# A change to a kernel

A Trainium2 kernel in raw Bass. Each change is traced through the code before it is run; then its result is given, and at the end why.

## The inputs

From the reference program:

~~~python
D_MODEL = 1024
BATCH = 1
SEQ = 512
DEPTH = 2
N_A_LAYERS = DEPTH // 2
N_B_LAYERS = DEPTH - N_A_LAYERS
EPS = 1e-6
A_HEADS = 8
A_DK = 128
A_DV = 256
A_QK_W = A_HEADS * A_DK
A_V_W = A_HEADS * A_DV
A_CONV_CH = 2 * A_QK_W + A_V_W
A_IN_W = A_CONV_CH + A_V_W + 2 * A_HEADS
CONV_W = 4
CHUNK = 64
B_Q_HEADS = 32
B_KV_HEADS = 4
B_GROUP = B_Q_HEADS // B_KV_HEADS
B_HD = 64
B_W = B_Q_HEADS * B_HD
B_KV_W = B_KV_HEADS * B_HD
WINDOW = 128
BLOCK = 128
N_BUCKETS = 32
MAX_DIST = 128
N_MIXERS = 2
POOL_WINDOWS = (2, 4, 8, 16)
N_POOL_GROUPS = len(POOL_WINDOWS)
POOL_GROUP_DIM = D_MODEL // N_POOL_GROUPS
CONV_KERNEL = 31
D_FF = ((8 * D_MODEL // 3 + 255) // 256) * 256
RMS_EPS = 1e-6
LN_EPS = 1e-5
FFN_RESIDUAL_WEIGHT = 0.5
N_POOL_LAYERS = len(range(0, DEPTH, N_MIXERS))
N_CONV_LAYERS = len(range(1, DEPTH, N_MIXERS))
_drawn_inputs = setup_inputs
def setup_inputs(seed=0):
    out = dict(first_inputs(seed))
    for name, value in second_inputs(seed + 1).items():
        if name != "x":
            out[name + "_2"] = value
    return out
def setup_inputs(seed=0):
    import zlib
    import numpy as np
    out = dict(_drawn_inputs(seed))
    spreads = {}
    factors = {'a_norm': 2.756,
     'a_o_gain': 4.891,
     'kv_norm': 8.0,
     'k_gain': 8.0,
     'b_norm': 8.0,
     'b_q_gain': 8.0,
     'b_sinks': 64.0,
     'pool_b_2': 200.0,
     'conv_b_pw1_2': 200.0,
     'conv_b_dw_2': 200.0,
     'conv_ln_b_2': 200.0,
     'conv_b_pw2_2': 200.0,
     'norm_g_2': 8.0,
     'ffn_w_in_2': 4.272,
     'ffn_w_out_2': 4.262,
     'pool_w_2': 2.956,
     'pool_scale_2': 32.184,
     'conv_w_pw1_2': 35.339,
     'conv_w_dw_2': 35.662,
     'conv_ln_g_2': 64.0,
     'conv_w_pw2_2': 26.998}
    for name, (base, spread) in spreads.items():
        noise = np.random.default_rng([zlib.crc32(name.encode()), seed]).standard_normal(out[name].shape)
        drawn = base * np.exp(spread * noise) if base else spread * noise
        out[name] = __import__('jax').numpy.asarray(drawn.astype(out[name].dtype))
    for name, factor in factors.items():
        out[name] = (out[name] * factor).astype(out[name].dtype)
    return out
~~~

## The kernel

This version passes the check below. Parts that the changes do not touch are left out, as marked.

~~~python
import math
from contextlib import ExitStack
import numpy as np
import concourse.bass as bass
from concourse import mybir
F32 = mybir.dt.float32
F32R = mybir.dt.float32r
ACT = mybir.ActivationFunctionType
ALU = mybir.AluOpType
P = 128
D = 1024
T = 512
# ... lines 13 to 23 left out
FF = 2816
FF_STEPS = FF // 256
HT = T // 2
PLAIN = 2
# ... lines 28 to 34 left out
BK = 32
# ... lines 36 to 42 left out
FF_TILES = "II" + "IIO" * (FF_STEPS - 1) + "O"
# ... lines 44 to 61 left out
def weight_slot(t):
    f = sum(t > first + 4 for first in T_FF)
    if f and t < T_FF[f - 1] + 2 + 3 * (FF_STEPS - 1):
# ... lines 65 to 77 left out
class Marks:
    def __init__(self, sem, names):
        self.sem, self.names = sem, names
        self.n, self.pos, self.next = len(names), {x: k for k, x in enumerate(names)}, 0
        assert len(self.pos) == self.n
    def begin(self, eng, done=0):
        if done < self.n:
            eng.sem_inc(self.sem, self.n - done)
# ... lines 86 to 90 left out
    def wait(self, eng, name, i=0):
        eng.wait_ge(self.sem, i * self.n + (self.n + self.pos[name] + 1))
    def before(self, eng, name, i=0):
        eng.wait_ge(self.sem, i * self.n + (self.pos[name] + 1))
# ... lines 95 to 117 left out
def build(nc, x, a_norm, a_w_in, a_conv, a_A_log, a_dt_bias, a_o_gain, a_w_out, kv_norm, w_kv,
# ... lines 119 to 122 left out
    with ctx:
        def sb(name, shape, dt=F32, into=ctx):
            return into.enter_context(nc.sbuf_tensor(name, shape, dt))
        def sem(name):
            return ctx.enter_context(nc.semaphore(name))
# ... lines 128 to 231 left out
        mix_s1, mix_s2 = (x[:].rearrange("p (k n) -> p k n", n=P) for x in (n_sum, n_rb))
# ... lines 233 to 257 left out
        raw_loaded = [sem("raw_loaded0"), sem("raw_loaded1")]
        hi_done = sem("hi_done")
        lo_done = sem("lo_done")
# ... lines 261 to 298 left out
        def load(sp, t, src, i=None, period=0):
            sp.wait_ge(lo_done, at(lambda u: u - 2 + SPLIT_CREDIT + 1, t, i, period))
            n = 1024 if len(src.shape) == 3 and src.shape[1] == 2 else 256
            dst = w_raw[:, t % 2].rearrange("p (k n) -> p k n", n=n)
            sp.dma_start(dst, src).then_inc(raw_loaded[t % 2], 16)
        def round_tile(act, t, i=None, period=0):
            act.wait_ge(raw_loaded[t % 2], at(lambda u: 16 * (u // 2 + 1), t, i, period))
            if t >= 2 or i is not None:
                act.wait_ge(chunk_done, at(lambda u: chunks_before(u - 1) + CHUNK_CREDIT, t, i, period))
            nc.scalar.activation(w_hi[:, weight_slot(t)], w_raw[:, t % 2], ACT.Copy).then_inc(hi_done, 1)
        def split_tile(dve, t, i=None, period=0):
            dve.wait_ge(hi_done, at(lambda u: u + 1, t, i, period))
            nc.vector.tensor_tensor(w_lo[:, weight_slot(t)], w_raw[:, t % 2], w_hi[:, weight_slot(t)].bitcast(F32),
                                    ALU.subtract).then_inc(lo_done, 1)
        def arriving(pe, h_from, wh, wl, banks, read=None, behind={}):
            for k in range(KC):
                pe.wait_ge(h_ready, h_from + k + 1)
                for c in range(2):
# ... lines 317 to 322 left out
                    elif c == 1 and read is not None:
# ... lines 324 to 333 left out
        def pe_tile(pe, t, i=None, period=0, h_from=None, all_free=False, between=None, read=None, behind={}):
            kind, slot = TILES[t], weight_slot(t)
            pe.wait_ge(lo_done, at(lambda u: u + 1 + SPLIT_CREDIT, t, i, period))
# ... lines 337 to 374 left out
        def wait_chunk(eng, t, c, i=None, period=0):
            eng.wait_ge(chunk_done, at(chunks_before, t, i, period) + (c + 1 + CHUNK_CREDIT))
        def out_added(eng, t, n):
            eng.wait_ge(out_free, out_before(t) + n + 1 + OUT_CREDIT)
        def in_all_free(eng, t, i=None, period=0):
            eng.wait_ge(in_free, at(in_before, t, i, period) + IN_CREDIT)
        def out_all_free(eng, t, i=None, period=0):
            eng.wait_ge(out_free, at(out_before, t, i, period) + OUT_CREDIT)
        def act_squares(act, m, ready, src=None):
            for n in range(KC):
# ... lines 385 to 387 left out
                elif m and n == 1:
                    act.wait_ge(stat_ready, m)
                elif m:
                    act.wait_ge(sum_ready, 7 * m)
                nc.scalar.activation(n_sq[:, n % 2], (xT if src is None else src)[:, n], ACT.Square).then_inc(sq_ready, 1)
        def pe_warm(n, bank):
            for _ in range(n):
                nc.tensor.matmul(ps[:, bank], ones[:], level_mask[:, 0:4], start=True, stop=True)
        def pe_sums(pe, m, t, bank=6, warm=0):
# ... lines 397 to 401 left out
            else:
                pe.wait_ge(total_ready, TOTALED.index(m) + 1)
# ... lines 404 to 419 left out
        def pe_spread(pe, m):
            pe.wait_ge(wide_ready, SPREAD.index(m) + 1)
# ... lines 422 to 425 left out
        def act_root(act, m, e=0, bank=6):
            nc.scalar.activation(table_junk[:], eps[:, 0:1], ACT.Sqrt).then_inc(junk_ready, 1)
            act.wait_ge(stat_ready, m + 1)
            if m:
                act.wait_ge(inv_ready, ROOTED.index(m))
# ... lines 431 to 438 left out
        def dve_inverse(dve, m):
            dve.wait_ge(root_ready, ROOTED.index(m) + 1)
# ... lines 441 to 443 left out
        def dve_widen(dve, m):
            dve_inverse(dve, m)
            dve.wait_ge(inv_ready, ROOTED.index(m) + 1)
# ... lines 447 to 449 left out
        def dve_copied(dve, m):
            dve.wait_ge(bcast_ready, SPREAD.index(m) + 1)
            nc.vector.tensor_copy(n_rstd[:], ps[:, 7]).then_inc(rstd_ready, 1)
            dve.wait_ge(rstd_ready, COPIED.index(m) + 1)
        def dve_rstd(dve, m, copied=False, meanwhile=None):
# ... lines 455 to 462 left out
            else:
                dve.wait_ge(bcast_ready, SPREAD.index(m) + 1)
        def dve_h(dve, m, q, gain, prev_tile=None):
            rstd = n_rstd[:] if m in COPIED else ps[:, 7]
            for n in range(KC + 1):
# ... lines 468 to 477 left out
                if n >= 1:
                    dve.wait_ge(h_hi_ready, 8 * q + n)
                    nc.vector.tensor_tensor(h_lo[:, n - 1], n_h[:, (n - 1) % 2],
                                            h_hi[:, n - 1].bitcast(F32), ALU.subtract).then_inc(h_ready, 1)
        def act_h(act, q, after={}):
            for n in range(KC):
                act.wait_ge(hf_ready, 8 * SCALED.index(q) + n + 1)
                nc.scalar.activation(h_hi[:, n], n_h[:, n % 2], ACT.Copy).then_inc(h_hi_ready, 1)
                if n in after:
                    after[n]()
        def act_gained(act, m, q, t, gain, last=None):
            for n in range(KC):
                out_added(act, t, n)
                nc.scalar.activation(h_hi[:, n], xT[:, n], ACT.Copy, scale=col(*gain(n))).then_inc(h_hi_ready, 1)
# ... lines 492 to 498 left out
        def dve_gained(dve, q, gain, add):
            for n in range(KC + 1):
                if n < KC:
                    add(n)
                if n >= 1:
                    dve.wait_ge(h_hi_ready, 8 * q + n)
                    nc.vector.scalar_tensor_tensor(h_lo[:, n - 1], xT[:, n - 1], col(*gain(n - 1)),
                                                   h_hi[:, n - 1].bitcast(F32), ALU.mult, ALU.subtract
# ... lines 507 to 522 left out
        ROWS = [slice(BK * n, BK * n + BK) for n in range(4)]
# ... lines 524 to 587 left out
        def act_gates(act):
            g = gate
            gates_pe.wait(act, "abT")
            gates_act.done("abc", nc.scalar.activation(masked[0:16, 0], ps[0:16, 6], ACT.Copy))
# ... lines 592 to 602 left out
        def act_decays(act):
            g = gate
            for u, row in enumerate(("grow", "brow")):
                gates_pe.wait(act, row)
                gates_act.done(row, nc.scalar.activation(k_dec[0:A_HEADS, u], ps[0:A_HEADS, 4 + u], ACT.Copy))
# ... lines 608 to 613 left out
        def dve_gates(dve):
# ... lines 615 to 628 left out
            gates_dve.done("lost", v.tensor_tensor(g["t1"][:], g["t1"][:], g["t0"][:], ALU.subtract))
# ... lines 630 to 654 left out
        def pe_filler(pe, tiles, i=None, period=0, h_from=None):
            def parts():
                for u in tiles:
                    pe.wait_ge(lo_done, at(lambda w: w + 1 + SPLIT_CREDIT, u, i, period))
                    wh, wl = w_hi[:, weight_slot(u)], w_lo[:, weight_slot(u)]
                    if h_from is not None and u == tiles[0]:
                        pe.wait_ge(in_free, in_before(u) + IN_CREDIT - 2)
                        arriving(pe, h_from, wh, wl, (0, 1))
                        for _ in range(2 * KC):
# ... lines 664 to 839 left out
        def act_take_q(act, c, i):
# ... lines 841 to 847 left out
            elif not isinstance(i, int):
                n_dve.before(act, f"cv{c + 6}{TAPS - 1}", i)
            nc.scalar.activation(conv_in[:, c % 2, TAPS - 1:], ps[:, c % 2], ACT.Copy).then_inc(in_free, 1)
# ... lines 851 to 873 left out
        def act_a(act, i):
# ... lines 875 to 883 left out
            def rounded(k):
# ... lines 885 to 888 left out
                elif held and k >= 6:
# ... lines 890 to 933 left out
            for n in range(2):
                ins = fn(pairs_of(hinv[ROWS[n]], 64)[:, :, n * BK:n * BK + BK], pairs_of(binv[ROWS[n]], BK), ACT.Copy)
            a_act.done("blocks", ins)
            for n, r in enumerate(ROWS):
                ins = fn(tiles_of(inv_T[r], n), pairs_of(binv_T[r], BK), ACT.Copy)
# ... lines 939 to 941 left out
            for a in heads:
                a_pe.wait(act, f"nw{a}", i)
                a_act.done(f"nw{a}", fn(neg_wT[:, a], ps[:, 2 + a], ACT.Copy, scale=-1.0))
            for c in range(TC):
                for a in heads:
# ... lines 947 to 949 left out
                    a_act.done(f"vn{c}{a}", fn(v_new[:, a], ps[:, 4 + a, 0:A_DV], ACT.Copy))
                if c == 0:
                    take(2)
                elif c == 2:
# ... lines 954 to 969 left out
            def operands():
                for a in heads:
                    if last:
                        wait_chunk(act, T_KV - 4 + a, 7)
                    for d in range(2):
                        a_dve.wait(act, f"gt{a}{d}", i)
                        fn(a_hi[:, a, d], z_gate[:, 2 * a + d], ACT.Copy).then_inc(a_hi_ready, 1)
# ... lines 977 to 990 left out
        def dve_pair(dve, t, src, i=None, period=0):
            buf = pairs_before(t) % 2
            for d in range(2):
                dve.wait_ge(a_hi_ready, at(lambda u: 2 * pairs_before(u), t, i, period) + (d + 1))
                ins = nc.vector.tensor_tensor(a_lo[:, buf, d], src[:, d], a_hi[:, buf, d].bitcast(F32), ALU.subtract)
# ... lines 996 to 1034 left out
        def dve_a(dve, i):
# ... lines 1036 to 1041 left out
            def split(k):
# ... lines 1043 to 1046 left out
                elif held and k >= 6:
# ... lines 1048 to 1094 left out
            a_dve.done("u1", v.tensor_tensor(pairs_of(binv_T, BK), mask8(LEVELS), pairs_of(binv_T, BK), ALU.subtract))
# ... lines 1096 to 1100 left out
            for l in lv:
# ... lines 1102 to 1105 left out
                elif l == 2:
# ... lines 1107 to 1110 left out
                a_dve.done(f"U{l}", v.tensor_tensor(binv_T, binv_T, ps[:, 5, 0:8 * BK], ALU.subtract))
# ... lines 1112 to 1114 left out
                elif l == 2 and not last:
# ... lines 1116 to 1274 left out
        def act_kv(act):
# ... lines 1276 to 1293 left out
            kv_act.done("vt", fn(v_tok[:].rearrange("p q c -> p (q c)"),
                                 ps[:, 2:4].rearrange("p k t -> p (k t)"), ACT.Copy))
            act_q_root(act, -1, 1, 4)
            for j in range(B_KV):
                kv_pe.wait(act, f"kr{j}")
                kv_act.done(f"kr{j}", fn(k_rev[:, j], ps[:, 2 + j], ACT.Copy, scale=B_HD ** -0.5))
# ... lines 1300 to 1436 left out
        def act_q_take(act, c, t, i, j, pp):
            wait_chunk(act, t, c, i, NB)
            q_act.done(f"sq{c}{pp}", nc.scalar.activation(q_sq[:, c], ps[:, c], ACT.Square))
            nc.scalar.activation(q_cur[:, 1 - pp, c], ps[:, c], ACT.Copy).then_inc(in_free, 1)
# ... lines 1441 to 1443 left out
        def act_q_hi(act, j, pp):
            b_pe.wait(act, f"S3{pp}", j)
            for c in range(2):
                q_act.wait(act, f"sq{c}{pp}", j)
                q_act.done(f"hi{c}{pp}", nc.scalar.activation(q_hi[:, pp, c], q_sq[:, c], ACT.Copy))
# ... lines 1449 to 1457 left out
        def act_group(act, j):
            if not isinstance(j, int) or j:
                b_pe.wait(act, "pv31", j - 1)
            b_act.done("kc1", nc.scalar.activation(
                k_cur[:], k_rev[:, bass.ds(j, 1), :].rearrange("p o t -> p (o t)"), ACT.Copy))
            b_act.done("vc1", nc.scalar.activation(
                v_cur[:], v_rev[:, :, bass.ds(j, 1), :].rearrange("p q o d -> p q (o d)"), ACT.Copy))
        def act_b(act, j, pp):
# ... lines 1466 to 1477 left out
            def copy(b):
                b_pe.wait(act, f"pt{b}{pp}", j)
                m(f"pc{b}", fn(probs_T[:, b % 2, 0].rearrange("p h q -> p (h q)"), ps[:, 4], ACT.Copy))
# ... lines 1481 to 1496 left out
            def operand():
                for c in range(2):
                    b_dve.wait(act, f"gt{c}{pp}", j)
                    fn(a_hi[:, pp, c], zb_gate[:, pp, c], ACT.Copy).then_inc(a_hi_ready, 1)
# ... lines 1501 to 1509 left out
        def dve_q_lo(dve, j, pp):
            for c in range(2):
                q_act.wait(dve, f"hi{c}{pp}", j)
                q_dve.done(f"lo{c}{pp}", nc.vector.tensor_tensor(q_lo[:, c], q_sq[:, c], q_hi[:, pp, c].bitcast(F32), ALU.subtract))
# ... lines 1514 to 1519 left out
        def dve_b(dve, j, pp):
# ... lines 1521 to 1526 left out
            def tops(b):
# ... lines 1528 to 1543 left out
                m(f"sd{b}", v.tensor_tensor(r["sinkd"], r["sink"], r["top"], ALU.subtract))
# ... lines 1545 to 1560 left out
            split_tile(dve, t + 1, j, NB)
            tops(2)
            norms(1)
            copy(1)
            tops(3)
            norms(2)
            copy(2)
            norms(3)
            if not last:
                dve_q_lo(dve, j, pp)
            copy(3)
            if not last:
                split_tile(dve, t + 2, j, NB)
            b_pe.wait(dve, f"pv3{pp}", j)
            for c in range(2):
                o = ps[:, 6:8].rearrange("p k (b c q) -> p c k b q", b=2, c=2)[:, c]
                z = zb_gate[:, pp, c].rearrange("p (k b q) -> p k b q", k=2, b=2)
                m(f"gt{c}", v.tensor_tensor(z, z, o, ALU.mult))
            t_out, i = b_out_tile(j, pp)
            dve_pair(dve, t_out, zb_gate[:, pp], i, NB)
            if not last:
                dve_q_scale(dve, j, pp)
            if last:
                dve_gained(dve, 3, gain_of("norm_g", 0), lambda n: add_chunks(dve, t_out, (n,), i, NB))
            else:
                add_chunks(dve, t_out, range(0, 2), i, NB)
                split_tile(dve, t + 3, j, NB)
                add_chunks(dve, t_out, range(2, 8), i, NB)
        f_silu, f_gated = sem("f_silu"), sem("f_gated")
        band_stored, band_loaded = sem("band_stored"), sem("band_loaded")
        MIX = (1, 2, 5, 6, 7, 3, 4)
        MIX_SUMS = (5, 6, 7, 3)
        STEPS = FF_STEPS - PLAIN
        mix_sums, mix_hi, mix_lo = sem("mix_sums"), sem("mix_hi"), sem("mix_lo")
        hs_made, hs_summed, hs_hi, hs_lo = sem("hs_made"), sem("hs_summed"), sem("hs_hi"), sem("hs_lo")
        mix_pe = Marks(sem("mix_pe"), ["g1", "g2", "g5", "g6", "u1", "u2", "g7", "u6", "u5", "g3", "g4", "u7", "u3", "u4"])
        mix_act = Marks(sem("mix_act"), ["p1g", "p5g", "u2g", "p1u", "u2u", "p5u", "s22", "s0", "s21"])
        mix_dve = Marks(sem("mix_dve"), ["c11g", "c11u", "c22g", "c12g", "c22u", "h22", "c12u", "h0"])
        MIX_BANK = {"g": {1: 0, 6: 0, 7: 0, 4: 0, 2: 1, 5: 3, 3: 3}, "u": {1: 2, 6: 2, 7: 2, 4: 2, 2: 1, 5: 1, 3: 1}}
        def half_bank(b):
            return ps[:, b, 0:HT]
        def step_at(f, s):
            return f * STEPS + s - PLAIN
        def step_tile(f, s, u):
            return T_FF[f] + 2 + 3 * (s - 1) + "guo".index(u)
        def corner(t, r, c):
            raw = w_raw[:, t % 2].rearrange("p (j k i n) -> p j i k n", j=2, i=2, n=P)
            return raw[:, c, r]
        def mix_weight(t, x):
            return {1: lambda: corner(t, 0, 0), 2: lambda: corner(t, 0, 1), 5: lambda: mix_s1, 6: lambda: mix_s2,
                    7: lambda: corner(t, 1, 0), 3: lambda: corner(t, 0, 1), 4: lambda: corner(t, 1, 1)}[x]()
        def mix_slot(f, u, x):
            q = MIX.index(x)
            if u == "g":
                parts = wg[:, q, 0], wg[:, q, 1]
            elif q < 4:
                w, c = 1 - weight_slot(T_FF[f]), slice(q * T, q * T + T)
                parts = w_hi[:, w, c], w_lo[:, w, c]
            else:
                parts = wu[:, q - 4, 0], wu[:, q - 4, 1]
            return [p.rearrange("p (k n) -> p k n", n=P) for p in parts]
        def mix_input(x):
            q = MIX.index(x)
            return mix_early[:, q] if q < 3 else mix_late[:, q - 3]
        def pe_mix(pe, f, s, u, x):
            i, t, q = step_at(f, s), step_tile(f, s, u), MIX.index(x)
            if q == 6:
                pe.wait_ge(lo_done, t + 1 + SPLIT_CREDIT)
            else:
                pe.wait_ge(mix_lo, 6 * (2 * i + "gu".index(u)) + q + 1)
            if s == PLAIN:
                pe.wait_ge(hs_lo, 7 * f + q + 1)
            name = f"{u}{x}"
            if name == "g1":
                in_all_free(pe, t)
            elif x in (6, 7):
                mix_act.wait(pe, f"{'p1' if x == 6 else 'u2'}{u}", i)
            elif x == 3:
                mix_act.wait(pe, f"p5{u}", i)
            elif x == 4:
                mix_dve.wait(pe, f"c22{u}", i)
            elif name in ("u2", "u5"):
                mix_dve.wait(pe, "c11g" if name == "u2" else "c11u", i)
            wh, wl = mix_slot(f, u, x)
            dst, src, first = half_bank(MIX_BANK[u][x]), mix_input(x), x in (1, 2, 5)
            for k in range(4):
                mm = lambda w, part, start, stop: nc.tensor.matmul(dst, w[:, k], src[:, k, part], start=start, stop=stop,
                                                                   skip_group_check=not first)
                ins = mm(wh, 0, first and k == 0, False)
                if name == "u7" and k == 0:
                    ins.then_inc(chunk_done, 4)
                mm(wh, 1, False, False)
                ins = mm(wl, 0, False, k == 3)
            mix_pe.done(name, ins)
        def pe_ff(pe, f, m, q):
            t = T_FF[f]
            pe_tile(pe, t, h_from=8 * q, all_free=True)
            pe_sums(pe, m, t)
            pe_tile(pe, t + 1, between=lambda: pe_spread(pe, m))
            for s in range(1, PLAIN):
                for u in "guo":
                    pe_tile(pe, step_tile(f, s, u))
            for s in range(PLAIN, FF_STEPS):
                for u, x in (("g", 1), ("g", 2), ("g", 5), ("g", 6), ("u", 1), ("u", 2), ("g", 7), ("u", 6), ("u", 5),
                             ("g", 3), ("g", 4), ("u", 7)):
                    pe_mix(pe, f, s, u, x)
                to = step_tile(f, s, "o")
                pe.wait_ge(lo_done, to + 1 + SPLIT_CREDIT)
                pe.wait_ge(pair_ready, pairs_before(to) + 1)
                pe_out(pe, to, range(0, 3))
                pe_mix(pe, f, s, "u", 3)
                pe_mix(pe, f, s, "u", 4)
                pe_out(pe, to, range(3, 8))
            pe_tile(pe, t + 2 + 3 * (FF_STEPS - 1))
        def f_count(f, s, c):
            return 2 * (PLAIN * f + s) + c + 1
        def ff_silu(act, t, c):
            act.wait_ge(in_free, in_before(t) + (c + 1 + IN_CREDIT))
            nc.scalar.activation(f_gate[:, c], f_gate[:, c], ACT.Silu).then_inc(f_silu, 1)
# ... lines 1680 to 1699 stand in the diff
            for c in range(2):
                gp_gated(pool, f, 0, c)
            pool.wait_ge(hs_made, 8 * f + 8)
            tt(mix_t3[:], hs_b[:, :, right], hs_a[:, :, right], ALU.subtract).then_inc(hs_summed, 1)
            pool.wait_ge(hs_summed, 4 * f + 1)
            tt(hs_a[:, :, right], hs_a[:, :, right], hs_a[:, :, left], ALU.subtract).then_inc(hs_summed, 1)
            gp_gated(pool, f, 1, 0)
            pool.wait_ge(hs_summed, 4 * f + 2)
            tt(mix_t2[:], hs_b[:, :, right], hs_a[:, :, right], ALU.subtract).then_inc(hs_summed, 1)
# ... lines 1709 to 1717 stand in the diff
                nc.scalar.activation(a_hi[:, a_buf(f, t), c], f_hid[:, c], ACT.Copy).then_inc(a_hi_ready, 1)
        def a_tile(f, t):
            s = (t - T_FF[f] + 1) // 3
            return T_FF[f] + 4 + 3 * s if s < FF_STEPS - 1 else T_FF[f] + 2 + 3 * (FF_STEPS - 1)
        def a_buf(f, t):
            return pairs_before(a_tile(f, t)) % 2
        def act_mix(act, f, s, u, *xs):
            i, t = step_at(f, s), step_tile(f, s, u)
            j = 2 * i + "gu".index(u)
            for x in xs:
                q = MIX.index(x)
                if q == 0:
                    act.wait_ge(raw_loaded[t % 2], 16 * (t // 2 + 1))
                if x in MIX_SUMS:
                    act.wait_ge(mix_sums, 4 * j + MIX_SUMS.index(x) + 1)
                mix_pe.before(act, f"{u}{x}", i)
                if s == PLAIN and q >= 4:
                    act.wait_ge(hs_lo, 7 * f + 7)
                elif s == PLAIN and u == "u":
                    act.wait_ge(chunk_done, chunks_before(step_tile(f, PLAIN - 1, "o")) + CHUNK_CREDIT)
                nc.scalar.activation(mix_slot(f, u, x)[0], mix_weight(t, x), ACT.Copy).then_inc(hi_done if q == 6 else mix_hi, 1)
        def dve_mix(dve, f, s, u, *xs):
            t = step_tile(f, s, u)
            j = 2 * step_at(f, s) + "gu".index(u)
            for x in xs:
                q = MIX.index(x)
                if q == 6:
                    dve.wait_ge(hi_done, t + 1)
                else:
                    dve.wait_ge(mix_hi, 6 * j + q + 1)
                hi, lo = mix_slot(f, u, x)
                nc.vector.tensor_tensor(lo, mix_weight(t, x), hi.bitcast(F32), ALU.subtract
                                        ).then_inc(lo_done if q == 6 else mix_lo, 1)
        HS = {1: lambda: hs_a[:, :, 0:HT], 2: lambda: hs_b[:, :, 0:HT], 5: lambda: hs_a[:, :, HT:T], 6: lambda: mix_t2[:],
              7: lambda: mix_t3[:], 3: lambda: hs_b[:, :, HT:T], 4: lambda: mix_t4}
        HS_SUM = {7: 1, 5: 2, 6: 3, 4: 4}
        def act_hs(act, f, *xs):
            for x in xs:
                if x in HS_SUM:
                    act.wait_ge(hs_summed, 4 * f + HS_SUM[x])
                else:
                    act.wait_ge(hs_made, 8 * f + 8)
                if x == 6:
                    act.wait_ge(chunk_done, chunks_before(step_tile(f, PLAIN - 1, "o")) + CHUNK_CREDIT)
                nc.scalar.activation(mix_input(x)[:, :, 0], HS[x](), ACT.Copy).then_inc(hs_hi, 1)
        def dve_hs(dve, f, *xs):
            for x in xs:
                dve.wait_ge(hs_hi, 7 * f + MIX.index(x) + 1)
                into = mix_input(x)
                nc.vector.tensor_tensor(into[:, :, 1], HS[x](), into[:, :, 0].bitcast(F32), ALU.subtract).then_inc(hs_lo, 1)
        def mix_out_round(act, f, s):
            t = step_tile(f, s, "o")
            act.wait_ge(raw_loaded[t % 2], 16 * (t // 2 + 1))
            act.wait_ge(chunk_done, chunks_before(t - 2) + CHUNK_CREDIT)
            nc.scalar.activation(w_hi[:, weight_slot(t)], w_raw[:, t % 2], ACT.Copy).then_inc(hi_done, 1)
        def act_step(act, f, s):
            i, fn, m = step_at(f, s), nc.scalar.activation, mix_act.done
            pe_done = lambda name: mix_pe.wait(act, name, i)
            def weights(u, *xs, of=1):
                if s + of < FF_STEPS:
                    act_mix(act, f, s + of, u, *xs)
            first = s == PLAIN
            if not first:
                mix_out_round(act, f, s)
            pe_done("g1")
            m("p1g", fn(f_gate[:, 0, 0:HT], half_bank(0), ACT.Copy))
            if first:
                weights("u", 5, 6, of=0)
            else:
                weights("g", 1, 2, 5)
            pe_done("g5")
            m("p5g", fn(f_gate[:, 1, HT:T], half_bank(3), ACT.Copy))
            pe_done("g6")
            m("u2g", fn(f_gate[:, 0, HT:T], half_bank(0), ACT.Copy))
            if first:
                weights("u", 7, of=0)
            else:
                weights("g", 6)
            pe_done("u1")
            act.wait_ge(pair_ready, pairs_before(step_tile(f, s, "o")) + 1)
            m("p1u", fn(f_hid[:, 0, 0:HT], half_bank(2), ACT.Copy))
            if first:
                weights("u", 3, 4, of=0)
                mix_out_round(act, f, s)
            else:
                weights("g", 7)
            pe_done("u6")
            m("u2u", fn(f_hid[:, 0, HT:T], half_bank(2), ACT.Copy))
            pe_done("u5")
            m("p5u", fn(f_hid[:, 1, HT:T], half_bank(1), ACT.Copy))
            mix_dve.wait(act, "c22g", i)
            m("s22", fn(f_gate[:, 1, HT:T], f_gate[:, 1, HT:T], ACT.Silu))
            if first:
                weights("g", 1, 2)
            else:
                weights("u", 1, 2, 5)
# ... lines 1814 to 1817 left out
            if first:
                weights("g", 5, 6, 7, 3, 4)
                weights("u", 1, 2)
            else:
                weights("g", 3, 4)
                weights("u", 6, 7)
                weights("u", 3)
            if s == FF_STEPS - 1:
                round_tile(act, step_tile(f, s, "o") + 1)
            buf = pairs_before(step_tile(f, s, "o") + (3 if s < FF_STEPS - 1 else 1)) % 2
            mix_dve.wait(act, "h0", i)
            fn(a_hi[:, buf, 0], f_hid[:, 0], ACT.Copy).then_inc(a_hi_ready, 1)
            if not first:
                weights("u", 4)
            act.wait_ge(in_free, in_before(step_tile(f, s, "g")) + 4 + IN_CREDIT)
            mix_dve.wait(act, "h22", i)
            fn(a_hi[:, buf, 1], f_hid[:, 1], ACT.Copy).then_inc(a_hi_ready, 1)
            if first:
                weights("u", 5, 6, 7, 3, 4)
        def dve_step(dve, f, s):
            i, v, m = step_at(f, s), nc.vector, mix_dve.done
            pe_done = lambda name: mix_pe.wait(dve, name, i)
            act_done = lambda name: mix_act.wait(dve, name, i)
            own = lambda name: mix_dve.wait(dve, name, i)
            to = step_tile(f, s, "o")
            gate = lambda r, c: f_gate[:, r, c * HT:c * HT + HT]
            hid = lambda r, c: f_hid[:, r, c * HT:c * HT + HT]
            def weights(u, *xs, of=1):
                if s + of < FF_STEPS:
                    dve_mix(dve, f, s + of, u, *xs)
            def add(*ns):
                add_chunks(dve, to, ns, scale=0.5)
            first = s == PLAIN
            if not first:
                split_tile(dve, to)
            pe_done("g2")
            act_done("p1g")
            m("c11g", v.tensor_tensor(gate(0, 0), half_bank(1), gate(0, 0), ALU.add))
# ... lines 1856 to 1862 stand in the diff
            if first:
                weights("u", 3, 4, of=0)
            pe_done("g7")
            act_done("p5g")
            m("c22g", v.tensor_tensor(gate(1, 1), half_bank(0), gate(1, 1), ALU.add))
            if first:
# ... lines 1869 to 1881 stand in the diff
            act_done("p5u")
            m("c22u", v.tensor_tensor(hid(1, 1), half_bank(2), hid(1, 1), ALU.add))
            own("c22u")
            act_done("s22")
            m("h22", v.tensor_tensor(hid(1, 1), hid(1, 1), gate(1, 1), ALU.mult))
            if first:
                weights("g", 5, 6)
            else:
                weights("u", 6)
            add(0)
            if first:
                weights("g", 7)
            else:
                weights("u", 7)
            add(1, 2)
            if s == FF_STEPS - 1:
                split_tile(dve, to + 1)
            pe_done("u3")
            act_done("u2u")
            m("c12u", v.tensor_tensor(hid(0, 1), half_bank(1), hid(0, 1), ALU.add))
            own("c12u")
            act_done("s0")
            m("h0", v.tensor_tensor(f_hid[:, 0], f_hid[:, 0], f_gate[:, 0], ALU.mult))
            if first:
                weights("g", 3)
            else:
                weights("u", 3)
            pe_done("u4")
            act_done("s21")
            v.tensor_tensor(hid(1, 0), half_bank(2), gate(1, 0), ALU.mult).then_inc(in_free, 4)
            t_next = to + (3 if s < FF_STEPS - 1 else 1)
            base, buf = pairs_before(t_next), pairs_before(t_next) % 2
            def low(d):
                dve.wait_ge(a_hi_ready, 2 * base + d + 1)
                return v.tensor_tensor(a_lo[:, buf, d], f_hid[:, d], a_hi[:, buf, d].bitcast(F32), ALU.subtract)
            low(0)
            if first:
                weights("g", 4)
            else:
                weights("u", 4)
            add(3)
            low(1).then_inc(pair_ready, 1)
            if first:
                weights("u", 1)
# ... lines 1926 to 1931 stand in the diff
            add(6)
            if first:
                weights("u", 7, 3, 4)
            add(7)
        def act_ff(act, f, m):
            t = T_FF[f]
            act_root(act, m)
            round_tile(act, t + 2)
            for c in range(2):
                ff_silu(act, t, c)
            ff_round(act, f, t)
            u = t + 2
            round_tile(act, u + 1)
            ff_silu(act, u, 0)
            if f == 0:
                act.wait_ge(band_stored, 16)
            act_hs(act, f, 1, 2)
            round_tile(act, u + 2)
            ff_silu(act, u, 1)
            act_mix(act, f, PLAIN, "g", 1, 2)
            act_hs(act, f, 5)
            act_hs(act, f, 6, 7, 3, 4)
            ff_round(act, f, u)
            act_mix(act, f, PLAIN, "g", 5, 6, 7, 3, 4)
            act_mix(act, f, PLAIN, "u", 1, 2)
            for s in range(PLAIN, FF_STEPS):
                act_step(act, f, s)
            end = t + 2 + 3 * (FF_STEPS - 1)
            if end + 1 < len(TILES):
                round_tile(act, end + 1)
# ... lines 1962 to 1967 left out
                wait_chunk(dve, t + 1, c)
                dve.wait_ge(f_gated, f_count(f, s, c))
                nc.vector.tensor_tensor(f_hid[:, c], f_gate[:, c], ps[:, 2 + c], ALU.mult).then_inc(in_free, 1)
        def ff_pair(dve, f, t):
            u = a_tile(f, t)
            base, buf = pairs_before(u), pairs_before(u) % 2
            for d in range(2):
                dve.wait_ge(a_hi_ready, 2 * base + d + 1)
                ins = nc.vector.tensor_tensor(a_lo[:, buf, d], f_hid[:, d], a_hi[:, buf, d].bitcast(F32), ALU.subtract)
            ins.then_inc(pair_ready, 1)
        def dve_ff(dve, f, m, gain, ending):
            t = T_FF[f]
            split_tile(dve, t + 1)
            dve_widen(dve, m)
            split_tile(dve, t + 2)
            dve_copied(dve, m)
            for c in range(2):
                ff_scale(dve, t, c)
            if f == 0:
                dve.wait_ge(band_stored, 16)
            for n in range(KC):
                into = (hs_a if n < 4 else hs_b)[:, n % 4]
                nc.vector.scalar_tensor_tensor(into, xT[:, n], col(*gain(n)), n_rstd[:], ALU.mult, ALU.mult
                                               ).then_inc(hs_made, 1)
            ff_product(dve, f, t, 0)
            ff_pair(dve, f, t)
            u = t + 2
            split_tile(dve, u + 1)
            ff_scale(dve, u, 0)
            dve_hs(dve, f, 1, 2)
# ... lines 1998 to 2003 stand in the diff
            dve_hs(dve, f, 6)
            add(0)
            dve_hs(dve, f, 7)
            add(1)
            dve_hs(dve, f, 3)
            add(2)
            dve_hs(dve, f, 4)
            add(3)
            ff_pair(dve, f, u)
            dve_mix(dve, f, PLAIN, "g", 5)
            add(4)
            dve_mix(dve, f, PLAIN, "g", 6, 7)
            add(5)
# ... lines 2017 to 2022 stand in the diff
            ending(t + 2 + 3 * (FF_STEPS - 1))
        def dve_ff_next(dve, q, gain):
            def ending(end):
                split_tile(dve, end + 1)
                dve_gained(dve, q, gain, lambda n: add_chunks(dve, end, (n,), scale=0.5))
            return ending
        def dve_ff_stat(dve, m):
            def ending(end):
                add_chunks(dve, end, range(0, 8), scale=0.5, stat=m)
            return ending
        pool_step, pool_biased, pool_zeroed = sem("pool_step"), sem("pool_biased"), sem("pool_zeroed")
        POOL_BANK = (0, 2, 6, 0)
        pool_consts = sem("pool_consts")
        pool_g_made, pool_g_out = sem("pool_g_made"), sem("pool_g_out")
        def gp_pool_consts(pool):
            n = 0
            def step(ins):
                nonlocal n
                n += 1
                ins.then_inc(pool_consts, 1)
                return n
            inv_cnt = n_h[:].rearrange("p u t -> p (u t)")[:, 0:T + 2 * POOL_PAD]
            width_ = P + 2 * POOL_PAD
            for g in range(4):
                step(pool.memset(inv_cnt, 1.0 / (2 << g)))
                pool.wait_ge(pool_consts, n)
                w = 2 << g
                for x in [*range(w // 2), *range(T - w // 2 + 1, T)]:
                    count = min(x + w // 2, T) - max(x - w // 2, 0)
# ... lines 2052 to 2064 left out
                step(nc.gpsimd.tensor_tensor(own, own, ident[:].rearrange("p (o q) -> p o q", o=1)
                                             .to_broadcast([P, TC, P]), ALU.subtract))
            return n
        POOL_CONSTS = 4 + sum((2 << g) - 1 for g in range(4)) + 4 * (TC + 2)
        def pe_pool(pe, q):
# ... lines 2070 to 2095 left out
            pe.wait_ge(lo_done, T_POOL + 1 + SPLIT_CREDIT)
# ... lines 2097 to 2109 left out
        def act_pool_out(act, g):
            act.wait_ge(pool_g_made, g + 1)
            act.wait_ge(inv_ready, POOL_STAT + 1)
            for c in range(TC):
                b = POOL_BANK[g] + c // 2
                ins = nc.scalar.activation(pool_g[:, g, c], ps[:, b, (c % 2) * 256:(c % 2) * 256 + 256],
                                           ACT.Copy, scale=tok[:, 4 + c:5 + c])
# ... lines 2117 to 2168 left out
        def pe_conv(pe, m, q):
# ... lines 2170 to 2179 left out
            for n in range(KC):
# ... lines 2181 to 2184 left out
                elif n == KC - 2:
# ... lines 2186 to 2203 left out
        def pe_first_out(pe):
            t = T_PW2
            pe.wait_ge(lo_done, t + 1 + SPLIT_CREDIT)
# ... lines 2207 to 2257 left out
        def act_conv(act, m):
# ... lines 2259 to 2262 left out
            for n in range(KC):
# ... lines 2264 to 2266 left out
                elif n < 2:
# ... lines 2268 to 2277 left out
            def rounded(n):
                ln_act.wait(act, f"s{n}")
                buf = pairs_before(T_PW2 + n // 2) % 2
                nc.scalar.activation(a_hi[:, buf, n % 2], dw_y[:, n], ACT.Copy).then_inc(a_hi_ready, 1)
# ... lines 2282 to 2327 left out
        def dve_conv(dve, m):
# ... lines 2329 to 2366 left out
            for d in range(2):
                dve.wait_ge(a_hi_ready, 2 * pairs_before(T_PW2) + d + 1)
                v.tensor_tensor(a_lo[:, buf, d], dw_y[:, d], a_hi[:, buf, d].bitcast(F32), ALU.subtract
# ... lines 2370 to 2402 left out
        def load_rows(eng, half):
            n = 0
            for name, v, rows in (
# ... lines 2406 to 2420 left out
                if n % 2 == half:
                    eng.dma_start(param_rows[r:r + rows, b], v).then_inc(rows_loaded, 16)
# ... lines 2423 to 2427 left out
            eng.dma_start(param_rows[:, 1], dw[0:P]).then_inc(rows_loaded, 16)
            eng.dma_start(param_rows[0:DW_ROWS - P, 2], dw[P:DW_ROWS]).then_inc(rows_loaded, 16)
            for name, v in (("k_gain", k_gain.rearrange("(o d) -> o d", o=1)), ("q_gain", b_q_gain)):
                r = PARAMS[name] % P
                for u in range(2):
                    eng.dma_start(param_rows[r:r + 1, 4, u * B_HD:(u + 1) * B_HD], v).then_inc(rows_loaded, 16)
# ... lines 2434 to 2491 left out
        def gp_a(pool, i):
# ... lines 2493 to 2499 left out
            nc.gpsimd.tensor_tensor(pairs_of(inv_T[:].rearrange("p a t -> p (a t)"), P), same, same, ALU.subtract)
            a_act.wait(pool, "d1", i)
            corner = ident[ROWS[0], 0:BK].rearrange("p (o q) -> p o q", o=1).to_broadcast([BK, 8, BK])
            a_gp.done("zero", nc.gpsimd.tensor_tensor(pairs_of(hinv[ROWS[0]], 64)[:, :, BK:2 * BK], corner, corner, ALU.subtract))
# ... lines 2504 to 2529 left out
        def dve_setup(dve):
            v = nc.vector
            dve.sem_inc(lo_done, SPLIT_CREDIT)
# ... lines 2533 to 2540 left out
        def dve_first_tile(dve):
            dve.wait_ge(wab_round, 1)
            nc.vector.tensor_tensor(wab_lo[:], wab_raw[:], wab_hi[:].bitcast(F32), ALU.subtract).then_inc(wab_ready, 1)
# ... lines 2544 to 2557 left out
        def act_last(act, m, t):
            nc.scalar.activation(table_junk[:], eps[:, 0:1], ACT.Sqrt).then_inc(junk_ready, 1)
            for n in range(KC):
# ... lines 2561 to 2563 left out
                elif n == 1:
# ... lines 2565 to 2568 left out
                nc.scalar.activation(dw_y[:, n], xT[:, n], ACT.Copy, scale=col("final_g", n)).then_inc(y_gained, 1)
            act.wait_ge(stat_ready, m + 1)
            act.wait_ge(inv_ready, ROOTED.index(m))
            nc.scalar.activation(tok[:, 0:4], ps[:, 6, 0:4], ACT.Sqrt, bias=eps[:, 0:1],
                                 scale=1.0 / D).then_inc(root_ready, 1)
            act.wait_ge(inv_ready, ROOTED.index(m) + 1)
            for q in range(TC):
                act.wait_ge(y_pe, q + 1)
                nc.scalar.activation(y_tok[:, q, 0:T], ps[:, 2 * q], ACT.Copy, scale=tok[:, 4 + q:5 + q]).then_inc(y_act, 1)
        def dve_last(dve, m):
            v = nc.vector
            dve_inverse(dve, m)
            dve.wait_ge(inv_ready, ROOTED.index(m) + 1)
# ... lines 2582 to 2584 left out
        def pe_last(pe, m):
# ... lines 2586 to 2599 left out
            pe.wait_ge(root_ready, ROOTED.index(m) + 1)
# ... lines 2601 to 2611 left out
        def end_of(f):
            return T_FF[f] + 2 + 3 * (FF_STEPS - 1)
# ... lines 2614 to 2617 left out
        def _(sp):
# ... lines 2619 to 2650 left out
            def ff(f):
# ... lines 2652 to 2655 left out
                for k in range(1, FF_STEPS):
                    c = 256 * k
                    load(sp, step_tile(f, k, "g"), cols256(w_in, slice(c, c + 256)))
                    load(sp, step_tile(f, k, "u"), cols256(w_in, slice(FF + c, FF + c + 256)))
                    load(sp, step_tile(f, k, "o"), rows256(w_out, slice(c - 256, c)))
# ... lines 2661 to 2675 left out
        def _(pool):
# ... lines 2677 to 2715 left out
        def _(act):
# ... lines 2717 to 2720 left out
            nc.scalar.activation(wab_hi[:], wab_raw[:], ACT.Copy).then_inc(wab_round, 1)
# ... lines 2722 to 2757 left out
        def _(dve):
# ... lines 2759 to 2790 left out
        def _(pe):
# ... lines 2792 to 2837 left out
~~~

## The check

Each version is built for the chip and then run in the instruction-level simulator with its race detector on. The run must end, and the outputs must be finite and agree with the reference within bounds. A version can fail by a data race, a semaphore race, a deadlock, NaN or inf, wrong values, a read of memory that it has not written, or a refusal by the build. The simulator fills memory that was never written with NaN and refuses most reads of bytes that still belong to an earlier tile. The race detector takes semaphore waits and drains, with what follows from them, as order. Queue order serves between TensorE's matmuls and transposes, except in the row-tile case below; on another engine it does not order a compute instruction's write after an earlier compute instruction's read, whatever the distance. It also counts as data races, when nothing orders them, two engines on one PSUM bank and 32-partition quadrant, reads included; two matmuls from different row tiles of one tiling mode into one bank and quadrant; and two Pool instructions in which different Q7 cores both read or both write the same 16 partitions, the cores being counted from each operand's start partition. A wait on an engine's compute instruction covers its earlier compute instructions. Most reads of SBUF or PSUM bytes last written under another tensor's name are refused, padding included.

## Change 1, to the kernel above

~~~diff
--- before.py
+++ after.py
@@ -1680,20 +1680,28 @@
         def gp_gated(pool, f, s, c):
             pool.wait_ge(f_silu, f_count(f, s, c))
             nc.gpsimd.tensor_tensor(f_gate[:, c], f_gate[:, c], n_rstd[:], ALU.mult).then_inc(f_gated, 1)
-        def gp_step(pool, f, s, u):
-            tt, t, j = nc.gpsimd.tensor_tensor, step_tile(f, s, u), 2 * step_at(f, s) + "gu".index(u)
-            pool.wait_ge(raw_loaded[t % 2], 16 * (t // 2 + 1))
-            if j:
-                pool.wait_ge(mix_lo, 6 * (j - 1) + 3)
-            tt(mix_s1, corner(t, 1, 0), corner(t, 1, 1), ALU.add).then_inc(mix_sums, 1)
-            if j:
-                pool.wait_ge(mix_lo, 6 * (j - 1) + 4)
-            pool.wait_ge(mix_sums, 4 * j + 1)
-            tt(mix_s2, mix_s1, corner(t, 0, 0), ALU.subtract).then_inc(mix_sums, 1)
-            tt(corner(t, 1, 0), corner(t, 0, 0), corner(t, 1, 0), ALU.subtract).then_inc(mix_sums, 1)
-            pool.wait_ge(mix_lo, 6 * j + 2)
-            pool.wait_ge(mix_sums, 4 * j + 2)
-            tt(corner(t, 0, 1), corner(t, 0, 1), mix_s2, ALU.subtract).then_inc(mix_sums, 1)
+        def dve_sums(dve, f, s, u, *xs):
+            if s >= FF_STEPS:
+                return
+            tt, t, j = nc.vector.tensor_tensor, step_tile(f, s, u), 2 * step_at(f, s) + "gu".index(u)
+            for x in xs:
+                if x == 5:
+                    dve.wait_ge(raw_loaded[t % 2], 16 * (t // 2 + 1))
+                    if j:
+                        dve.wait_ge(mix_lo, 6 * (j - 1) + 3)
+                    ins = tt(mix_s1, corner(t, 1, 0), corner(t, 1, 1), ALU.add)
+                elif x == 6:
+                    if j:
+                        dve.wait_ge(mix_lo, 6 * (j - 1) + 4)
+                    dve.wait_ge(mix_sums, 4 * j + 1)
+                    ins = tt(mix_s2, mix_s1, corner(t, 0, 0), ALU.subtract)
+                elif x == 7:
+                    ins = tt(corner(t, 1, 0), corner(t, 0, 0), corner(t, 1, 0), ALU.subtract)
+                else:
+                    dve.wait_ge(mix_lo, 6 * j + 2)
+                    dve.wait_ge(mix_sums, 4 * j + 2)
+                    ins = tt(corner(t, 0, 1), corner(t, 0, 1), mix_s2, ALU.subtract)
+                ins.then_inc(mix_sums, 1)
         def gp_ff(pool, f):
             tt = nc.gpsimd.tensor_tensor
             left, right = slice(0, HT), slice(HT, T)
@@ -1709,9 +1717,6 @@
             gp_gated(pool, f, 1, 1)
             pool.wait_ge(hs_summed, 4 * f + 3)
             tt(mix_t4, hs_b[:, :, left], mix_t2[:], ALU.subtract).then_inc(hs_summed, 1)
-            for s in range(PLAIN, FF_STEPS):
-                gp_step(pool, f, s, "g")
-                gp_step(pool, f, s, "u")
         def ff_round(act, f, t):
             for c in range(2):
                 act.wait_ge(in_free, in_before(t) + (c + 3 + IN_CREDIT))
@@ -1856,7 +1861,10 @@
             if first:
                 weights("u", 5, 6, 7, of=0)
             else:
-                weights("g", 1, 2, 5, 6)
+                dve_sums(dve, f, s + 1, "g", 5, 6, 7)
+                weights("g", 1, 2)
+                dve_sums(dve, f, s + 1, "g", 3)
+                weights("g", 5, 6)
             pe_done("u2")
             act_done("p1u")
             m("c11u", v.tensor_tensor(hid(0, 0), half_bank(1), hid(0, 0), ALU.add))
@@ -1869,13 +1877,16 @@
                 split_tile(dve, to)
             else:
                 weights("g", 7)
+                dve_sums(dve, f, s + 1, "u", 5, 6)
                 weights("u", 1, 2)
             pe_done("g3")
             act_done("u2g")
             m("c12g", v.tensor_tensor(gate(0, 1), half_bank(3), gate(0, 1), ALU.add))
             if first:
                 weights("g", 1, 2)
+                dve_sums(dve, f, s + 1, "g", 5, 6, 7, 3)
             else:
+                dve_sums(dve, f, s + 1, "u", 7, 3)
                 weights("u", 5)
                 weights("g", 3, 4)
             pe_done("u7")
@@ -1926,6 +1937,7 @@
             add(4)
             if first:
                 weights("u", 2)
+                dve_sums(dve, f, s + 1, "u", 5, 6, 7, 3)
             add(5)
             if first:
                 weights("u", 5, 6)
@@ -1998,6 +2010,7 @@
             ff_scale(dve, u, 1)
             split_tile(dve, u + 2)
             dve_mix(dve, f, PLAIN, "g", 1, 2)
+            dve_sums(dve, f, PLAIN, "g", 5, 6, 7, 3)
             dve_hs(dve, f, 5)
             ff_product(dve, f, u, 1)
             add = lambda *ns: add_chunks(dve, u + 2, ns, scale=0.5)
@@ -2017,6 +2030,7 @@
             dve_mix(dve, f, PLAIN, "g", 3, 4)
             add(6)
             dve_mix(dve, f, PLAIN, "u", 1, 2)
+            dve_sums(dve, f, PLAIN, "u", 5, 6, 7, 3)
             add(7)
             for s in range(PLAIN, FF_STEPS):
                 dve_step(dve, f, s)
~~~

### Trace

1. The diff, hunk by hunk.
- Hunk 1: `gp_step` (GpSimd) becomes `dve_sums` (VectorE). It touches `mix_s1`, `mix_s2` (views of `n_sum`, `n_rb`), corners (1,0) and (0,1) of `w_raw[:, t % 2]`, and semaphores `raw_loaded`, `mix_lo`, `mix_sums`.
- Hunk 2: `gp_ff` loses its loop over steps.
- Hunks 3 and 4, in `dve_step`, other than the first step: g 5,6,7; g 1,2 weights; g 3; later u 5,6, then u 7,3. First step: g 5,6,7,3 after weights g 1,2.
- Hunk 5, first step: u 5,6,7,3 after weights u 2.
- Hunks 6 and 7, in `dve_ff`: g 5,6,7,3 after mix g 1,2; u 5,6,7,3 after mix u 1,2.

2. Legality. Each operand is a `[P, 4, 128]` fp32 view in SBUF at partition 0. `corner` gives p, k, n after two indices, and `mix_s1` is rearranged to the same shape. VectorE takes two SBUF tensor inputs. The Trainium skill page on VectorE warns about two inputs that start in different quadrants; all start in quadrant 0 here. No space is added and no PSUM is touched.

3. Count of `mix_sums`. STEPS is 9, so j runs 0 to 17 for f=0 and 18 to 35 for f=1. `MIX_SUMS = (5, 6, 7, 3)` expects counts 4j+1 to 4j+4 in that order. `dve_ff` emits j=0 (5,6,7,3), then j=1. The first step, s=2, emits s+1=3: j=2, then j=3. Step s=3 emits j=4 as 5,6,7 then 3, and j=5 as 5,6 then 7,3. At s=10, s+1=11 meets `if s >= FF_STEPS: return`, so j=17 is the last. Then f=1 begins at j=18. Order and totals agree with the ACT waits. One engine makes all increments, so no wait can be met by a different increment.

4. Does an in-place write overtake an earlier read on VectorE? Queue order does not serve there. x=7 writes corner (1,0), which the x=5 sum reads. The x=6 branch always precedes it and holds `dve.wait_ge(mix_sums, 4 * j + 1)`, which is the x=5 completion. x=3 writes corner (0,1), which weight 2 reads on both engines. `dve.wait_ge(mix_lo, 6 * j + 2)` covers the VectorE read, and through `mix_hi` the ScalarE read. x=3 reads `mix_s2`, covered by `4 * j + 2`. Corner (0,0) and corner (1,1) are never written by sums. Closed.

5. Reuse of `mix_s1`. Earlier readers are the x=6 sum of j-1 and ScalarE and VectorE weight 5 of j-1. `mix_lo` at 6(j-1)+3 is the VectorE weight 5 instruction; it waited for ScalarE, and it follows the x=6 sum in the queue in every placement (j=4: sums 5,6,7 before weights 5). Reuse of `mix_s2`: 6(j-1)+4 covers weight 6, and the x=3 sum of j-1 lies before the x=5 sum of j, whose completion is waited for as 4j+1. Both reuses are ordered.

6. Can VectorE now wait for its own later instruction? These waits used to stand on another engine.
- j=0: no `mix_lo` wait except 2 for x=3; `dve_mix(dve, f, PLAIN, "g", 1, 2)` stands before. Fine.
- j=1: needs 3 and 4, then 8. Weights g 5, g 6,7, g 3,4 and u 1,2 all stand before it, giving 8.
- j=2 (first step): needs 9 and 10, u weights 5,6, issued as `weights("u", 5, 6, 7, of=0)`; then 14, after `weights("g", 1, 2)`.
- j=3: needs 15 and 16, g 5,6, issued after h22; then 20, u 1 and u 2 before it.
- j=4 (s=3): needs 21 and 22, u 5,6 of the first step's end; 26 follows weights g 1,2.
- j=5: needs 27 and 28, from `weights("g", 5, 6)`; 32 for x=3 stands after `weights("u", 1, 2)`.
- j=16 and 17, at s=9, repeat j=4 and 5. j=18 needs 105 and 106 of 108 already made by f=0, then 110 after g 1,2.
No self-wait.

7. Raw tiles. `load` of t waits for split t-2. g of s+1 is T+3s+2, so it needs u of s (T+3s), whose weight 4 is at the end of step s-1, or `weights("u", 3, 4, of=0)` in the first step. u of s+1 needs o of s, split at the start of `dve_step`, or by `split_tile(dve, to)` in the first step before hunk 5. In `dve_ff`, g of s=2 is T+5, which needs T+3, split by `split_tile(dve, u + 1)`; u is T+6, which needs T+4, split by `split_tile(dve, u + 2)`. All come before the new waits. Overwriting is safe too: weight 4 raises `lo_done` after all four sums of the tile in the queue.

8. A cycle with ScalarE? In a later step ScalarE runs p1g, then weights g 1,2,5, where 5 needs sum 4j+1. VectorE reaches that sum after c11g, which needs g2 and p1g, both earlier. ScalarE g 6 and g 7 need sums issued in the same group. VectorE weights 5,6 need ScalarE g 6, which depends on PE g5 and g6 and not on c11u. Then p1u, c11u, u5, p5u and c22g follow. After s22 ScalarE runs u 1,2,5; sum u 5 stands before VectorE `weights("u", 1, 2)`, so neither waits on the other. Sums u 7,3 come after c12g, and ScalarE asks for them only at `weights("u", 6, 7)` and `weights("u", 3)`. Lines 1814 to 1817 are left out, but those sums need only c12g and ScalarE u 1,2, which stand before those lines. In the first step, ScalarE g 5 needs j=2 sums, behind c12g and weights g 1,2; the VectorE c12g needs u2g, done long before.

9. `act_ff` asks for g 5,6,7,3 after its hs work; VectorE gives the j=0 sums before `dve_hs(dve, f, 5)` with no ScalarE wait beyond g 1,2, which ScalarE issues before `act_hs(act, f, 5)`. Sums for u come before `dve_step`, and ScalarE needs them after p1g. No cycle.

10. Is the first write of `n_sum` and `n_rb` too early? It now comes before the end of the Pool products. The other uses of these names are in left-out lines. VectorE has passed `dve_widen` (`root_ready`) and `dve_copied` (`bcast_ready`), so the norm statistic and the spread matmul are complete. The old Pool writer at j=0 had no extra wait for these tensors beyond `f_silu`, `hs_made`, `hs_summed` and the raw tile. Nothing printed reads them between.

11. Waits removed with the Pool loop. Pool loses `raw_loaded`, `mix_lo` and `mix_sums` waits, so later Pool work may start earlier. `gp_gated` of a next FFN waits for `f_silu`, and the hs sums wait for `hs_made`. That `hs_made` comes from VectorE, after the earlier FFN's `dve_hs` reads in its queue. Its writes to `mix_t2`, `mix_t3` and `mix_t4` are therefore ordered. Pool work between the FFNs is in lines left out; its own guards cannot be read. That is the residual risk.

12. Weighing. Counts, hazards and progress all close in the printed lines. The riskiest new access is the in-place x=7 write of corner (1,0) after a same-engine read, closed by `dve.wait_ge(mix_sums, 4 * j + 1)`. The arithmetic is unchanged. What remains is unseen Pool work that may have leaned on the removed waits, which would be a data race. The forecast is a pass.

Verdict before the run: it passes the check (chance of passing: 82 in 100).

### Result

The version deadlocked.

~~~text
DeadlockException: Deadlock detected!
simulate(): machine quiescent with 40 timeline(s) still parked — deadlock:
  core 0 I-17455: parked on SemWait { wait: SyncWait { sync_type: semaphore, id: 172, ant_name: Some("mix_dve"), wait_mode: sem_ge_imm, wait_value: Some(21), wait_reg: None }, receive_overhead_ns: 29 }
  core 0 I-17473
~~~

## Trying a fix

`mix_dve` >= 21 is `own("c22u")` at i=1 (s=3): 8 + 8 + 4 + 1; the message is cut after I-17473. VectorE stops after c12g (20) and before c22u. The change put `dve_sums(dve, f, s + 1, "u", 7, 3)` there, ahead of `weights("u", 5)`. For j=5, x=3 waits `mix_lo` >= 6*5+2 = 32. Later steps split u 1,2 before g 3: 24 from earlier tiles, g 1,2,5,6,7 make 29, u 1,2 make 31. The 32nd increment is u 5, behind the wait in the same queue; Pool could wait there, VectorE cannot. A repair has to issue u 5 first. Swapping the two lines does so and keeps the wait that guards corner (0,1). The first step and `dve_ff` split g 3 before u 1, so their counts hold.

~~~diff
--- before.py
+++ after.py
@@ -1887,6 +1887,6 @@
                 dve_sums(dve, f, s + 1, "g", 5, 6, 7, 3)
             else:
+                weights("u", 5)
                 dve_sums(dve, f, s + 1, "u", 7, 3)
-                weights("u", 5)
                 weights("g", 3, 4)
             pe_done("u7")
~~~

VectorE u 5 waits `mix_hi` >= 33, which is ScalarE g 3; that needs g sums already made and c12g, and no u 7 or u 3 sum. Then `mix_lo` reaches 32 and x=3 runs, still ordered after both reads of weight 2. The order of `mix_sums` stays 7, then 3, ahead of ScalarE u 6,7. A data race on `n_sum` or `n_rb`, whose other uses are left out, could have been hidden; a pass is still the likelier end. Chance of passing: 83 in 100.

The patched version passed the check.

The pass confirms the cause; the patch was not run on a chip. It cures the fault, though sum u 7 moves back too, unneeded. "is `own("c22u")`" is wrong: VectorE stops earlier, so likely PE's u 4 is parked, on `mix_dve.wait(pe, f"c22{u}", i)`. "A repair has to issue u 5 first" is too strong: at that call a wait for 31 also covers u 2. The c12g need of ScalarE g 3 rests on left-out lines.

## Why change 1 failed

For a u tile the threshold `6 * j + 2` in `dve_sums` is the count that u 2 reaches if all six g increments of its step precede u 2. In the later steps g 3 comes after u 2, so u 2 reaches only `6 * j + 1`, and u 5, issued behind the wait, would have been the increment that met it. Before the change the wait stood on Pool, so VectorE could go on and raise the count. A chip would hang too: by the printed code VectorE alone raises `mix_lo`, and the Trainium skill page on PSUM gives its queue as strict FIFO.

The trace in hindsight. Step 6 went wrong: "j=5: needs 27 and 28, from `weights("g", 5, 6)`; 32 for x=3 stands after `weights("u", 1, 2)`." It computed the threshold but did not count the instructions issued before it. The printed pair `weights("u", 5)` and `weights("g", 3, 4)`, directly below the added sums, shows what was missing. "j=16 and 17, at s=9, repeat j=4 and 5" carried the same error on, and "No self-wait" was false.

Step 8 inherits it in "those sums need only c12g and ScalarE u 1,2". It also misses that `mix_hi` is shifted: VectorE's u 2 waits for 32, which ScalarE reaches only with u 5, so its "neither waits on the other" is false. That wait is still met, since sum u 5 is issued earlier. Step 12's claim that progress closes falls with these.

Step 5 has the same slip without harm. It calls `mix_lo` at 6(j-1)+3 "the VectorE weight 5 instruction", but for j=6 that value is 33, which is g 3; u 5 is 32 and stands before it, so the reuse is still ordered. The data race that step 12 feared, in unseen Pool work, did not show in the patched version, which keeps the Pool loop removed.

To carry over. When waits on a shared counter move onto the engine that raises it, count the increments actually issued before each wait, in queue order, rather than trusting the index formula. Do this above all where two streams, such as g and u here, interleave out of the numbered order.
